# A change to a kernel

A Trainium2 kernel in raw Bass. Each change is traced through the code before it is run; then its result is given, and at the end why.

## The inputs

From the reference program:

~~~python
D_MODEL = 1024
BATCH = 1
SEQ = 256
DEPTH = 2
N_MIXERS = 2
SSM_EXPAND = 2
SSM_D_INNER = SSM_EXPAND * D_MODEL
SSM_HEADDIM = 64
SSM_N_HEADS = SSM_D_INNER // SSM_HEADDIM
SSM_N_GROUPS = 8
SSM_HEADS_PER_GROUP = SSM_N_HEADS // SSM_N_GROUPS
SSM_D_STATE = 128
SSM_CONV_K = 4
SSM_CHUNK = 128
SSM_CONV_DIM = SSM_D_INNER + 2 * SSM_N_GROUPS * SSM_D_STATE
SSM_IN_DIM = SSM_D_INNER + SSM_CONV_DIM + SSM_N_HEADS
ATTN_HEAD_DIM = 64
ATTN_N_HEADS = D_MODEL // (2 * ATTN_HEAD_DIM)
ATTN_V_DIM = 2 * ATTN_HEAD_DIM
ATTN_QKV_DIM = 3 * D_MODEL
ROT_DIM = ATTN_HEAD_DIM // 4
ROPE_THETA = 500000.0
Q_BLOCK = 128
MOE_GROUPS = 4
MOE_EXPERTS_PER_GROUP = 8
MOE_N_EXPERTS = MOE_GROUPS * MOE_EXPERTS_PER_GROUP
MOE_TOP_K = 2
MOE_D_FF = 512
MOE_BLOCK = 128
DEEPNORM_ALPHA = (2 * DEPTH) ** 0.25
DEEPNORM_BETA = (8 * DEPTH) ** -0.25
NORM_EPS = 1e-5
N_SSM_LAYERS = (DEPTH + N_MIXERS - 1) // N_MIXERS
N_ATTN_LAYERS = DEPTH // N_MIXERS
N_META = 16
EXPAND = 2
BLOCK = 128
def setup_inputs(seed=0):
    out = dict(first_inputs(seed))
    for name, value in second_inputs(seed + 1).items():
        if name != "x":
            out[name + "_2"] = value
    return out
def setup_inputs(seed=0):
    import zlib
    import numpy as np
    out = dict(_drawn_inputs(seed))
    spreads = {}
    factors = {'ssm_d': 5.437,
     'ssm_norm_w': 3.256,
     'attn_lam_k2': 3.53,
     'attn_subln_w': 5.825,
     'norm_g_2': 6.636,
     'mla_g_q_lat_2': 8.0,
     'mla_g_kv_lat_2': 8.0,
     'mla_g_qn_2': 8.0,
     'mla_g_kn_2': 8.0,
     'swa_g_qn_2': 8.0,
     'swa_g_kn_2': 8.0,
     'swa_sink_2': 8.0,
     'lru_b_a_2': 64.0,
     'lru_b_x_2': 63.924,
     'lru_conv_b_2': 8.0}
    for name, (base, spread) in spreads.items():
        noise = np.random.default_rng([zlib.crc32(name.encode()), seed]).standard_normal(out[name].shape)
        drawn = base * np.exp(spread * noise) if base else spread * noise
        out[name] = jnp.asarray(drawn.astype(out[name].dtype))
    for name, factor in factors.items():
        out[name] = (out[name] * factor).astype(out[name].dtype)
    return out
~~~

## The kernel

This version passes the check below. Parts that the changes do not touch are left out, as marked.

~~~python
import itertools
import math
from contextlib import ExitStack
import numpy as np
import concourse.bass as bass
from concourse import mybir
ALU = mybir.AluOpType
ACT = mybir.ActivationFunctionType
AXX = mybir.AxisListType.X
F32 = mybir.dt.float32
BF16 = mybir.dt.bfloat16
I32 = mybir.dt.int32
# ... lines 13 to 39 left out
    def __init__(self, sem, keys, after=None):
        self.sem, self.keys, self.raised, self.after = sem, list(keys), 0, after
# ... lines 42 to 46 left out
    def up(self, *key):
        assert self.keys[self.raised] == key, (self.keys[self.raised], key)
        assert not self.after or self.after.raised == len(self.after.keys)
        self.raised += 1
        return self.sem, 1
# ... lines 52 to 56 left out
    def up(self):
        self.n += 1
        return self.sem, 1
class Banks:
    def __init__(self, banks):
        self.banks, self.i, self.gone, self.at = list(banks), 0, {}, {}
    def take(self, key, gone):
        b = self.banks[self.i % len(self.banks)]
        self.i += 1
        before, self.gone[id(b)], self.at[key] = self.gone.get(id(b)), gone, b
        return b, before
# ... lines 68 to 76 left out
        self.gone[id(b)] = gone
# ... lines 78 to 81 left out
def bc(ap, axis, n):
    a = ap.unsqueeze(axis)
    s = list(a.shape)
    s[axis] = n
    return a.broadcast_to(s)
def area(t, at, shape):
    n = int(np.prod(shape))
    ap = t[:, at:at + n]
    if len(shape) == 2:
        ap = ap.rearrange("p (a b) -> p a b", a=shape[0])
    elif len(shape) == 3:
        ap = ap.rearrange("p (a b c) -> p a b c", a=shape[0], b=shape[1])
    elif len(shape) == 4:
        ap = ap.rearrange("p (a b c d) -> p a b c d", a=shape[0], b=shape[1], c=shape[2])
    return ap
# ... lines 97 to 105 left out
def build(nc, A, out):
    ctx = ExitStack()
    with ctx:
# ... lines 109 to 114 left out
        def then(before, *ranges):
            return Sig(before.sem, each(*ranges), before)
        ps = [ctx.enter_context(nc.psum_tensor(f"ps{i}", [128, 512], F32)) for i in range(8)]
        ring_t = sb("ring", [128, NSLOT, 4096])
        acum_rows = nc.dram_tensor("acum_rows", (32, 256), F32, kind="Internal").ap()
        cF = sb("cF", [128, 3, 128])
        ident, triu, triS = cF[:, 0, :], cF[:, 1, :], cF[:, 2, :]
# ... lines 122 to 124 left out
        ones = sb("ones", [128, 128])
# ... lines 126 to 133 left out
        xT, hm = xl[:, 0:3072].rearrange("p (k t) -> p k t", k=8), xl[:, 3072:4096]
# ... lines 135 to 138 left out
        work = sb("work", [128, 7680])
# ... lines 140 to 146 left out
        def hrows(t):
            return h[:, t, :] if t < 2 else hm
        def kview(k, n, n0=0, w=None):
            return lambda v: v[:, 0:k * n].rearrange("p (k n) -> p k n", k=k)[:, :, n0:n0 + (w or n)]
        def src(w, r0, r1, c0, c1):
            return w[r0:r1, c0:c1].rearrange("(k p) n -> p k n", p=128)
        def project(e, bout, lhs, rhs, ks, start=True, stop=True):
            ks = list(ks)
            for k in ks:
                i = e.matmul(bout, lhs(k), rhs(k), start=start and k == ks[0], stop=stop and k == ks[-1])
            return i
# ... lines 158 to 163 left out
        NORMS = [(s, t) for s in ("m0", "f0", "m1", "f1") for t in range(2)]
# ... lines 165 to 167 left out
        ln_out = Sig(sem("ln_out"), [k + (i,) for k in NORMS for i in range(2)])
# ... lines 169 to 173 left out
        dtA_in, acum_mm, dte_d, expa_e = (sig(n, range(1)) for n in ("dtA_in", "acum_mm", "dte_d", "expa_e"))
# ... lines 175 to 181 left out
        mm_S, S0_in = sig("mm_S", G8), sig("S0_in", G8)
# ... lines 183 to 209 left out
        sc_mm, sc_max, sc_exp = sig("sc_mm", H8, range(2)), sig("sc_max", H8), sig("sc_exp", H8, range(2))
# ... lines 211 to 214 left out
        spl_abs, spl_ln = then(dt_abs, range(1)), then(dt_ln, range(1))
        ZR = [(0, 2), (0, 0), (0, 1), (1, 2), (1, 0), (1, 1)]
        z_sq, z_var, z_rs = Sig(y_sq.sem, ZR, y_sq), Sig(y_var.sem, ZR, y_var), Sig(sem("z_rs"), ZR)
        mz_in, mzT_in = then(ygT_in, range(1)), then(cs_in, range(1))
        mx_in = then(mzT_in, range(1))
        z_in = Sig(y_norm.sem, ZR[1:], y_norm)
        z_mm = Sig(tr_y.sem, [k + (n,) for k in ZR for n in range(2 if k[0] or k[1] < 2 else 1)], tr_y)
        zT_in = Sig(gated.sem, [k + (n,) for k in ZR[1:] for n in range(2)], gated)
        lat_mm = Sig(out_mm.sem, each((2, 0, 1), range(2)), out_mm)
        lat_in, lat_m = then(mz_in, range(2), range(2)), then(off_in, (1, 0))
        kp_in, hm_zero = then(dtA_in, range(1)), then(sl_rs, range(1))
        cleared = then(hm_zero, range(1))
# ... lines 227 to 233 stand in the diff
        pk_in = Sig(sem("pk_in"), [k for k in pq_in.keys if k[0] < 5])
        pq_m, pk_m, kp_u = then(dte_d, range(4, 8)), then(e_sub, (4,)), sig("kp_u", range(4))
        NR = [(0, 0), (1, 0)] + [x for u in range(1, 8) for x in ([(0, u), (1, u)] if u <= 4 else [(0, u)])]
        nr_sq, nr_var, nr_rs, nr_in = (Sig(sem(n), NR) for n in ("nr_sq", "nr_var", "nr_rs", "nr_in"))
        TU = [(i, u, j) for i, u in NR for j in range(3 if u < 4 else 2)]
        tu_mm, tu_in = Sig(sem("tu_mm"), TU), Sig(sem("tu_in"), TU)
        es_mm = Sig(mm_seg.sem, [(u, j, t) for u in U8 for j in range(2) for t in range(2 if j else 3)], mm_seg)
        es_exp = then(nega_e, U8, range(2), range(3))
# ... lines 242 to 245 left out
        ev_mm, ev_in, mv_in = sig("ev_mm", U8, range(2)), sig("ev_in", U8, range(2)), then(acT_in, range(1, 4))
# ... lines 247 to 258 left out
        class Ring:
# ... lines 260 to 272 left out
            def view(self, *key):
                s = self.chunks[key][0]
                return xl[:, :] if s == NSLOT else ring_t[:, s, :]
# ... lines 276 to 280 left out
        ring = Ring()
# ... lines 282 to 358 left out
        gx, hx, hTx = area(big, 2048, (512,)), area(big, 2560, (512,)), area(big, 3072, (4, 128))
# ... lines 360 to 364 left out
        m = Arena(work, 7680)
# ... lines 366 to 368 left out
        oT = area(big, 0, (8, 256))
        qT = [area(big, 2048, (4, 256)), area(big, 3072, (4, 256))]
        kT = [area(ring_t[:, NSLOT - 1, :], i * 1024, (4, 256)) for i in range(2)]
        m = Arena(small, 704)
        m(32)
        zss, zrs = m(3, 2), m(4)
        s2 = [m(3, 2), m(3, 2)]
# ... lines 376 to 381 stand in the diff
        lat, junk = area(work, m.at, (3, 704)), area(work, m.at + 2112, (384,))
        sqb_q, uq = m(3, 2, 192), m(3, 2, 64)
        es, pt = [m(3, 272), m(3, 272)], [m(3, 272), m(3, 272)]
        RQ, RK = m(3, 2, 64), m(3, 2, 64)
        tail = ring_t[:, NSLOT - 2:NSLOT, :].rearrange("p s n -> p (s n)")
# ... lines 387 to 392 left out
        yT = area(big, 0, (16, 272))
        rt = lnb[:, :, :].rearrange("p a b -> p (a b)")
        squares = [sqb_q, area(rt, 576, (3, 2, 192))]
        cM, sM = area(rt, 0, (3, 32)), area(rt, 96, (3, 32))
        cS, sS = area(rt, 192, (3, 64)), area(rt, 384, (3, 64))
        m = Arena(work, 7680)
# ... lines 399 to 404 left out
        gate_b, up_b, th_b, row_b = ps[0], ps[1], ps[1], ps[2:4]
        def swt_b(p):
            return ps[0] if p else ps[1]
        macc = [[ps[4], ps[5]], [ps[6], ps[7]]]
        oacc = [[ps[2], ps[3]], [ps[7], ps[5]]]
        ab, eb, ob = Banks(ps), Banks(ps), Banks(ps)
        def tensor_warm(e, bank, n):
            for i in range(n):
                e.matmul(bank[:, :], identb, negU.rearrange("p a b -> p (a b)"), start=True, stop=True)
# ... lines 414 to 418 left out
        def tensor_in(e, g, part):
            i = g % 2
            wv = kview(8, 512)(ring.view("w", g))
# ... lines 422 to 443 left out
        def tensor_scan(e, g, part):
# ... lines 445 to 461 left out
            elif part == 1:
# ... lines 463 to 475 left out
                e.matmul(ps[6][:, 0:256], Bl, xde, start=True, stop=True).then_inc(*mm_S.up(g))
# ... lines 477 to 494 left out
        def tensor_out(e, k0, t, n):
# ... lines 496 to 503 left out
            wv = kview(8, 512)(ring.view("wo", k0, n))
            project(e, oacc[t][n][:, :], lambda k: ygT[:, k, t * 128:(t + 1) * 128], lambda k: wv[:, k - k0, :],
                    range(k0, k0 + 8), start=k0 == 0, stop=k0 == 8).then_inc(*out_mm.up(k0, t, n))
        def tensor_router(e, l, bank, turn, idle):
# ... lines 508 to 510 left out
            for t in range(2):
# ... lines 512 to 515 left out
                for n in range(2):
                    e.wait_ge(*ln_out(s, t, n))
# ... lines 518 to 529 left out
        def tensor_ranks(e, l, bank, counts, idle):
# ... lines 531 to 537 left out
            e.matmul(counts[:, 0:32], ones[:, :], mk[:, 1, :], start=False, stop=True).then_inc(*cnt_mm.up(l))
# ... lines 539 to 708 left out
        def tensor_qkv(e, hg, w, t, ks=range(8)):
# ... lines 710 to 715 left out
            wv = kview(8, 512)(ring.view("qkv", hg, w))
# ... lines 717 to 786 left out
        def tensor_attn_out(e, half, t, n):
# ... lines 788 to 794 left out
            wv = kview(4, 1024)(ring.view("ao", half))[:, :, n * 512:(n + 1) * 512]
# ... lines 796 to 801 left out
        def tensor_attention(e):
            for t in range(2):
                if t == 0:
                    tensor_warm(e, row_b[0], 12)
                for n in range(2):
                    e.wait_ge(*ln_out("f0", t, n))
# ... lines 808 to 814 left out
            e.matmul(ps[7][:, 0:2], ones[:, :], lp, start=True, stop=True).then_inc(*lam_mm.up(0))
# ... lines 816 to 857 left out
        def meta_proj(e, b, lhs, rhs, ks, cols, start=True, stop=True):
            ks = list(ks)
            for k in ks:
                j = k % 4
                i = e.matmul(b[32 * j:32 * j + 16, 0:cols], lhs(k), rhs(k), start=start and k < ks[0] + 4,
                             stop=stop and k > ks[-1] - 4)
            return i
        def mrows(u):
# ... lines 866 to 889 stand in the diff
            for j in range(n // 128):
                b, gone = eb.take(("lT", s, j), lT_in(s, j))
                if gone:
                    e.wait_ge(*gone)
                e.transpose(b[:, 256:272], lat[0:16, 2, a0 + j * 128:a0 + (j + 1) * 128], ident[0:16, 0:16])
            for j in range(n // 128):
                for t in range(2):
                    last = e.transpose(eb["lT", s, j][:, t * 128:(t + 1) * 128],
                                       lat[:, t, a0 + j * 128:a0 + (j + 1) * 128], ident)
                last.then_inc(*lT_mm.up(s, j))
        def tensor_rows(e, name, u, wv, cols, evict, evict_m, done):
            for t in range(3):
                b, gone = eb.take((name, u, t), evict(u, t) if t < 2 else evict_m(u))
                if gone:
                    e.wait_ge(*gone)
                if t < 2:
                    last = project(e, b[:, 0:cols], lambda k: xT[:, k, t * 128:(t + 1) * 128], wv, range(8))
                else:
                    last = meta_proj(e, b, lambda k: mzT[:, k, :], wv, range(8), cols)
                last.then_inc(*done.up(u, t))
        def tensor_proj_q(e, u):
# ... lines 911 to 933 left out
            else:
                if u % 2 == 0:
                    e.wait_ge(*ring("sq", u // 2 - 2))
                wv = kview(8, 512)(ring.view("sq", u // 2 - 2))
                o = (u % 2) * 256
                tensor_rows(e, "pq", u, lambda k: wv[:, k, o:o + 256], 256, pq_in, pq_m, pq_mm)
        def tensor_proj_kv(e, u):
# ... lines 941 to 959 left out
            elif u == 4:
                e.wait_ge(*ring("skv"))
                wv = kview(8, 512)(ring.view("skv"))
# ... lines 963 to 1054 left out
        def tensor_even_out(e, n, k0, t, part=None):
# ... lines 1056 to 1065 left out
            wv = kview(8, 512)(ring.view("eo", n, k0))
            cut = 6 if k0 else 4
            ks = range(8) if part is None else range(cut, 8) if part else range(cut)
            nt = 16 if t == 2 else 128
            first, final = k0 == 0 and ks[0] == 0, k0 == 8 and ks[-1] == 7
            if t == 2:
                last = meta_proj(e, b, lambda k: yT[:, k0 + k, 256:272], lambda k: wv[:, k, :], ks, 512, first, final)
            else:
                last = project(e, b[:, :], lambda k: yT[:, k0 + k, t * 128:t * 128 + nt], lambda k: wv[:, k, :], ks,
                               first, final)
            last.then_inc(*eo_mm.up(n, k0, t, part or 0))
            if k0 == 8 and n == 0 and part != 0:
                eb.give(b, eo_in(n, t))
        def tensor_even(e):
# ... lines 1080 to 1087 stand in the diff
                    b, gone = eb.take(("lat", t, c), lat_in(t, c) if t < 2 else lat_m(c))
                    if gone:
                        e.wait_ge(*gone)
                    if t == 2:
                        e.wait_ge(*ring("lat", c))
                    wv = kview(8, cols)(ring.view("lat", c))
# ... lines 1094 to 1112 stand in the diff
            tensor_turn_unit(e, 1, 0)
            for u in range(4):
                tensor_proj_q(e, u + 1)
                tensor_even_scores(e, u, 0)
                tensor_even_scores(e, u, 1)
                tensor_proj_kv(e, u + 1)
# ... lines 1119 to 1126 stand in the diff
                tensor_even_scores(e, u, 0)
                tensor_even_scores(e, u, 1)
                if u < 7:
                    tensor_proj_q(e, u + 1)
                if u == 7:
# ... lines 1132 to 1165 left out
        def tensor_odd_first(e, name, c0, c1):
            e.wait_ge(*ring("ow", 0))
            wv = kview(8, 512)(ring.view("ow", 0))
            done, gone_in, skip = (oc_mm, oc_in, 0) if name == "oc" else (og_mm, og_in, 16)
            d0 = max(c0, skip)
            for j in range(2):
# ... lines 1172 to 1178 left out
                if c1 == 272:
                    last.then_inc(*done.up(0, j))
        def tensor_odd_conv(e, cb):
            e.wait_ge(*ring("ow", cb))
            wv = kview(8, 512)(ring.view("ow", cb))
# ... lines 1184 to 1189 left out
        def tensor_odd_gate(e, cb):
            wv = kview(8, 512)(ring.view("ow", cb))
            for j in range(2):
# ... lines 1193 to 1195 left out
                project(e, b[:, 0:256], lambda k: wv[:, k, 256 + j * 128:256 + (j + 1) * 128],
                        lambda k: xT[:, k, 16:272], range(8)).then_inc(*og_mm.up(cb, j))
        def tensor_odd_gates(e, cb):
# ... lines 1199 to 1202 left out
            for i, (ki, j, r) in enumerate(each(range(2), range(2), range(2))):
# ... lines 1204 to 1206 left out
                c0 = 16 * r
                e.matmul(b[:, c0:272], wl[:, ki, r, (2 * cb + j) % 8, :], xc[cb % 2][:, j, c0:272], start=True,
                         stop=True).then_inc(*lr_mm.up(cb, i))
        def tensor_odd_out(e, k0, k1, n):
            c0 = k0 // 8 * 8
            e.wait_ge(*ring("oo", c0, n))
            if n == 0:
                e.wait_ge(*y_in(k1 // 2 - 1))
            wv = kview(8, 512)(ring.view("oo", c0, n))
            for nn, t, c, w in OUT:
# ... lines 1217 to 1224 left out
                if k0 != 8:
                    last.then_inc(*oo_mm.up(c0, n, t, c))
# ... lines 1227 to 1246 left out
        def tensor(e):
            e.wait_ge(*zeroed("ones"))
# ... lines 1249 to 1324 left out
        def scalar_mamba(e):
# ... lines 1326 to 1330 left out
            e.activation(t1, t1, ACT.Exp, scale=-1.0).then_inc(*as_.up())
# ... lines 1332 to 1337 left out
            e.activation(expa, acum, ACT.Exp).then_inc(*expa_e.up(0))
# ... lines 1339 to 1343 left out
            for g in range(8):
                e.wait_ge(*mm_cb(g))
                if g:
                    e.wait_ge(*mm_S(g - 1))
                e.copy(Bl, ps[1][:, 0:128]).then_inc(*Bl_in.up(g))
# ... lines 1349 to 1355 left out
                e.wait_ge(*mm_S(g))
                e.copy(S0, ps[6][:, 0:256]).then_inc(*S0_in.up(g))
                e.wait_ge(*gated(g))
                e.activation(xD[:, 0], yv[:, 0], ACT.Square, accum_out=ssq[:, 0:1]).then_inc(*as_.up())
                e.activation(xD[:, 1], yv[:, 1], ACT.Square, accum_out=ssq[:, 1:2]).then_inc(*y_sq.up(g))
# ... lines 1361 to 1364 left out
                e.activation(ygT[:, 2 * g, :], ps[4][:, 0:256], ACT.Copy, scale=C("norm_w", 2 * g)).then_inc(*as_.up())
                e.activation(ygT[:, 2 * g + 1, :], ps[4][:, 256:512], ACT.Copy,
                             scale=C("norm_w", 2 * g + 1)).then_inc(*ygT_in.up(g))
# ... lines 1368 to 1371 left out
            e.wait_ge(*z_rs(0, 2))
            e.activation(hm[0:16], hm[0:16], ACT.Copy, scale=mst[0:16, 0:1]).then_inc(*mz_in.up(0))
        def scalar_mixed(e, l, turn):
            for t in range(2):
                for n in range(2):
                    scalar_turned(e, f"m{l}", t, n, turn[n])
                if l == 0 and t == 0:
                    e.wait_ge(*z_mm(0, 2, 0))
                    for k in range(8):
                        e.activation(mzT[:, k, :], ps[6][:, k * 16:k * 16 + 16], ACT.Copy,
                                     scale=C("ng0", k)).then_inc(*(mzT_in.up(0) if k == 7 else as_.up()))
            e.wait_ge(*xT_in(f"m{l}", 1, 1))
            if l == 0:
                e.wait_ge(*zeroed("xT"))
# ... lines 1386 to 1400 left out
        def scalar_turned_w(e, l, p):
# ... lines 1402 to 1404 left out
            e.copy(SWT[:, p % 2, :, :], swt_b(p)[:, 0:256].rearrange("p (t n) -> p t n", t=2)).then_inc(*swt_in.up(l, p))
        def scalar_moe(e, l):
            e.copy(hb[:, 0], h[:, 0:2, :]).then_inc(*hb1_in.up(l))
# ... lines 1408 to 1410 left out
            e.copy(hb[:, 1], rest).then_inc(*hb2_in.up(l))
            for p in P16:
# ... lines 1413 to 1421 left out
                e.copy(hT, th_b[:, :].rearrange("p (f s) -> p f s", f=4)).then_inc(*hT_in.up(l, p))
# ... lines 1423 to 1432 left out
                e.copy(ys[:, 512:1024], row_b[1][:, :]).then_inc(*ys1.up(l, p))
            crowded(e, l, scalar_crowded, x_act, X_ACT, x_go_act, v)
        def scalar_qkv(e, hg, w, t):
            e.wait_ge(*qkv_mm(hg, w, t))
            e.copy((qs, ks_, vs_[hg])[w][:, t, :], ab["qkv", hg, w, t][:, :]).then_inc(*qkv_in.up(hg, w, t))
# ... lines 1438 to 1443 left out
        def scalar_scores(e, hd):
            i = hd % 2
            e.wait_ge(*sc_max(hd))
# ... lines 1447 to 1452 left out
        def scalar_turned_p(e, hd):
            e.wait_ge(*pT_mm(hd))
            e.copy(aT[hd % 2], ab["pT", hd][:, 0:384].rearrange("p (a b) -> p a b", a=3)).then_inc(*pT_in.up(hd))
        def scalar_values(e, hd):
            b = ab["av", hd]
            e.wait_ge(*av_mm(hd))
            e.copy(osb[:, hd % 4], b[:, 0:256].rearrange("p (t e) -> p t e", t=2)).then_inc(*as_.up())
            e.wait_ge(*as_())
            e.activation(b[:, 0:128], b[:, 0:128], ACT.Square, accum_out=ss[:, hd % 4, 0:1]).then_inc(*as_.up())
            e.activation(b[:, 128:256], b[:, 128:256], ACT.Square, accum_out=ss[:, hd % 4, 1:2]).then_inc(*av_in.up(hd))
        def scalar_subln(e, hg):
            for hp in range(2):
                e.wait_ge(*oT_mm(hg, hp))
                at = 4 * hg + 2 * hp
                e.activation(oT[:, at:at + 2, :], ab["oT", hg, hp][:, :].rearrange("p (h t) -> p h t", h=2),
                             ACT.Copy, scale=C("subln")).then_inc(*oT_in.up(hg, hp))
        def scalar_attention(e):
# ... lines 1470 to 1474 left out
            e.wait_ge(*ln_out("f0", 1, 1))
# ... lines 1476 to 1511 left out
                scalar_scores(e, hd + 1)
                scalar_turned_p(e, hd)
                scalar_values(e, hd)
            scalar_turned_p(e, 7)
            scalar_values(e, 7)
# ... lines 1517 to 1523 stand in the diff
            e.activation(yT[:, n, :], eb["eg", n][:, 0:272], ACT.Silu).then_inc(*eg_in.up(n))
        def two(b, a0):
            return b[:, a0:a0 + 256].rearrange("p (j d) -> p j d", j=2)
        def scalar_proj_q(e, u):
            for t in range(2 if u else 3):
                e.wait_ge(*pq_mm(u, t))
                b = eb["pq", u, t]
                if u < 4:
                    e.copy(UQ[:, t, :, :], b[:, 0:384].rearrange("p (j d) -> p j d", j=2)).then_inc(*pq_in.up(u, t))
                else:
                    e.copy(UQ[:, t, :, 0:128], two(b, 0)).then_inc(*pq_in.up(u, t))
        def scalar_proj_kv(e, u):
            for t in range(2 if u else 3):
# ... lines 1537 to 1539 left out
                e.copy(UK[:, t, :, 0:128], kv4[:, :, 0:128] if u < 4 else two(b, 0)).then_inc(*as_.up())
                e.copy(VM if t == 2 else vb[u % 2][:, t, :, :], kv4[:, :, 128:256] if u < 4 else two(b, 256)).then_inc(*pk_in.up(u, t))
        def scalar_norm(e, i, u):
# ... lines 1543 to 1553 left out
            e.activation(squares[i][:, 0:T, :, 0:D], (UQ, UK)[i][:, 0:T, :, 0:D], ACT.Square).then_inc(*nr_sq.up(i, u))
        def scalar_turned_unit(e, i, u):
            N, RR, M = ((QN, QR, QM), (KN, KR, KM))[i]
            n = 256 if 0 < u < 4 else 272
            for j in range(3 if u < 4 else 2):
                e.wait_ge(*tu_mm(i, u, j))
                b, to = eb["tu", i, u, j], N[u % 2][:, j, :] if j < 2 else RR[u % 2]
                if u == 0:
                    e.copy(M[:, j, :, :], b[:, 256:384].rearrange("p (u t) -> p u t", u=4)[:, :, 0:16]).then_inc(*as_.up())
                if i and j == 1 and 0 < u < 4:
                    e.wait_ge(*tu_in(1, 0, 2))
                    e.copy(N[u % 2][:, :, 256:272], M[:, 0:2, u, :]).then_inc(*as_.up())
                if i and j == 2 and 0 < u:
                    e.copy(RR[u % 2][:, 256:272], M[:, 2, u, :]).then_inc(*as_.up())
                e.copy(to[:, 0:n], b[:, 0:n]).then_inc(*tu_in.up(i, u, j))
        def scalar_even_scores(e, u, j):
            e.wait_ge(*es_max(u, j))
            for t in range(3):
                r, b = (mrows(j), eb["es", u, 0, 2]) if t == 2 else (slice(0, 128), eb["es", u, j, t])
                e.activation(es[j][r, t, :], b[r, 0:272], ACT.Exp, bias=mxn[j][r, t:t + 1],
                             scale=128 ** -0.5 if u >= 4 else 192 ** -0.5,
# ... lines 1575 to 1577 left out
        def scalar_even_turned_p(e, u, j):
            for kt in ((0, 1, 2) if u < 4 else (0, 2)):
                nk = 16 if kt == 2 else 128
                e.wait_ge(*tp_mm(u, j, kt))
                e.copy(pt[j][0:nk, kt, :], eb["tp", u, j, kt][0:nk, 0:272]).then_inc(*tp_a.up(u, j, kt))
        def scalar_latent_sums(e, t):
            for s, (a0, n) in enumerate(((0, 384), (384, 256))):
                e.wait_ge(*as_())
                i = e.activation(junk[:, 0:n], lat[:, t, a0:a0 + n], ACT.Square, scale=n ** -0.5,
                                 accum_out=s2[0][:, t, s:s + 1])
                i.then_inc(*(l_sq.up(t) if s else as_.up()))
        def scalar_latent(e, s):
            n, gname, dT = ((384, "gq", cqT), (256, "gkv", ckT))[s]
            for j in range(n // 128):
                e.wait_ge(*lT_mm(s, j))
                e.activation(dT[:, j, 0:272], eb["lT", s, j][:, 0:272], ACT.Copy, scale=C(gname, j)).then_inc(*lT_in.up(s, j))
        def scalar_even(e):
            e.copy(xT[:, :, 256:272], mzT[:, :, :]).then_inc(*mx_in.up(0))
# ... lines 1596 to 1598 left out
            e.wait_ge(*hm_zero(0))
            e.dma_start(hm[0:16], A["meta"]).then_inc(late, 16)
            e.dma_start(rt[:, 0:576], A["rope"]).then_inc(small_in, 16)
            e.wait_ge(*lat_m(0))
            scalar_latent_sums(e, 2)
# ... lines 1604 to 1610 stand in the diff
            scalar_gate(e, 0)
            scalar_gate(e, 1)
            scalar_latent(e, 0)
# ... lines 1614 to 1621 stand in the diff
            scalar_gate(e, 4)
            scalar_turned_unit(e, 1, 0)
            for u in range(4):
                scalar_proj_q(e, u + 1)
                scalar_even_scores(e, u, 0)
# ... lines 1627 to 1652 left out
            e.activation(spl, spl, ACT.Exp, scale=-1.0).then_inc(*as_.up())
# ... lines 1654 to 1668 left out
        def scalar_odd(e):
            scalar_odd_gate(e, 0)
            for cb in range(8):
# ... lines 1672 to 1681 left out
                for dst, scale, done in ((tt[i], spl, lt_in), (aa[i], sp3, la_in)):
                    for j, r in each(range(2), range(2)):
                        at = 16 * r + 2 * cb + j
                        a = e.activation(dst[:, j, r, 16 * r:272], rr[i][:, j, r, 16 * r:272], ACT.Tanh if done is lt_in else ACT.Exp,
                                         scale=scale[:, at:at + 1])
                        a.then_inc(*(done.up(cb) if j and r else as_.up()))
# ... lines 1688 to 1720 left out
        def vector_mamba(e):
# ... lines 1722 to 1738 left out
            e.tensor_tensor(dtA, dt, bc(nega, 1, 2), ALU.mult).then_inc(*dtA_in.up(0))
# ... lines 1740 to 1745 left out
            e.wait_ge(*expa_e(0))
            e.tensor_tensor(dte, dte, dt[:, 0, :], ALU.mult).then_inc(*vs.up())
            e.wait_ge(*vs())
            for g in range(8):
# ... lines 1750 to 1767 left out
                e.tensor_tensor(xD.rearrange("p t (h q) -> p t h q", h=4), x4,
                                bc(bc(R("ssm_d")[:, hs_], 1, 2), 3, 64), ALU.mult).then_inc(*xd_in.up(g))
                if g < 7:
                    vector_conv(e, g + 1, 0)
                if g == 0:
                    for t in range(2):
                        e.wait_ge(*mm_seg(t))
                        e.tensor_tensor(dec[:, t], ps[4 + t][:, :].rearrange("p (h l) -> p h l", h=4),
                                        bc(acum[:, t, hs_], 2, 128), ALU.subtract).then_inc(*dec_d.up(g, t))
# ... lines 1777 to 1790 left out
                e.tensor_tensor(xde.rearrange("p (h q) -> p h q", h=4),
                                ps[6][:, 0:256].rearrange("p (h q) -> p h q", h=4),
                                bc(expa[:, 1, hs_], 2, 64), ALU.mult).then_inc(*off_in.up(g))
# ... lines 1794 to 1805 left out
        def vector_residual(e, t, n, acc, done):
            hh = h[:, t, n * 512:(n + 1) * 512]
            e.wait_ge(*done(t, n))
            e.scalar_tensor_tensor(out=hh, in0=hh, scalar=ALPHA, in1=acc[n][:, :], op0=ALU.mult,
                                   op1=ALU.add).then_inc(*vs.up())
        def vector_stats(e, t, n):
            e.wait_ge(*vs())
            e.bn_stats(st[:, t, n, :], h[:, t, n * 512:(n + 1) * 512]).then_inc(*vs.up())
# ... lines 1814 to 1870 left out
        def vector_gates(e, l):
# ... lines 1872 to 1884 left out
            e.tensor_tensor(wg, tmp, bc(s4[:, :, 6], 2, 32), ALU.mult).then_inc(*vs.up())
            e.wait_ge(*vs())
            e.tensor_tensor(oh, oh, bc(s4[:, :, 7], 2, 32), ALU.mult).then_inc(*vs.up())
# ... lines 1888 to 1911 left out
        def vector_moe(e, l):
# ... lines 1913 to 1939 left out
            for p in P16:
# ... lines 1941 to 1958 left out
                e.tensor_copy(ys[:, 0:512], row_b[0][:, :]).then_inc(*ys0.up(l, p))
# ... lines 1960 to 1996 left out
        def vector_largest_score(e, hd):
# ... lines 1998 to 2004 left out
            e.tensor_scalar(mxs[i], mxs[i], -(64 ** -0.5), None, ALU.mult).then_inc(*sc_max.up(hd))
# ... lines 2006 to 2018 left out
        def vector_attention(e):
# ... lines 2020 to 2026 left out
            e.tensor_tensor(ang, bc(pf, 2, 8), bc(R("inv"), 1, 2), ALU.mult).then_inc(*vs.up())
# ... lines 2028 to 2056 left out
        def vector_subln(e, hg):
# ... lines 2058 to 2060 left out
            e.tensor_tensor(osb, osb, bc(ss, 3, 128), ALU.mult).then_inc(*sl_in.up(hg))
        def vector_meta_sum(e, x, dst, parts, done):
            for j, part in enumerate(parts):
# ... lines 2064 to 2068 left out
                    a = e.tensor_tensor(dst, x if j == 0 else dst, part, ALU.add)
                a.then_inc(*(done if done and j == 3 else vs.up()))
        def vector_rms_var(e, s, t):
            e.wait_ge(*z_sq(s, t))
            e.scalar_tensor_tensor(out=zrs[:, t:t + 1], in0=zss[:, t, 0:1], scalar=EPS2, in1=zss[:, t, 1:2], op0=ALU.add,
                                   op1=ALU.add).then_inc(*z_var.up(s, t))
# ... lines 2075 to 2087 stand in the diff
            e.tensor_scalar(s2[0][:, t, :], s2[0][:, t, :], EPS2, None, ALU.add).then_inc(*l_var.up(t))
        def vector_latent(e, t):
            e.wait_ge(*l_rs(t))
            if t < 2:
                e.wait_ge(*lat_in(t, 1))
            if t == 2:
                e.wait_ge(*cleared(0))
            for u in (range(4) if t == 2 else range(1)):
                r, to = (slice(0, 16), mrows(u)) if t == 2 else (slice(0, 128), slice(0, 128))
                e.tensor_copy(kp[to, t, :], lat[r, t, 640:704]).then_inc(*(kp_in.up(0) if t == 1 else vs.up()))
            for s, (a0, n) in enumerate(((0, 384), (384, 256))):
                e.tensor_scalar(lat[:, t, a0:a0 + n], lat[:, t, a0:a0 + n], s2[0][:, t, s:s + 1], None,
                                ALU.mult).then_inc(*(l_in.up(t) if s else vs.up()))
        def vector_norm(e, i, u):
            T = 2 if 0 < u < 4 else 3
            U, UR, ss2, sq = (x[:, 0:T] for x in (*((UQ, RQ), (UK, RK))[i], s2[0], squares[i]))
# ... lines 2104 to 2109 left out
            e.tensor_scalar(ss2, ss2, 1.0 / D, EPS2, ALU.mult, ALU.add).then_inc(*nr_var.up(i, u))
            e.wait_ge(*nr_rs(i, u))
            e.tensor_tensor(U[:, :, :, 0:D], U[:, :, :, 0:D], bc(ss2, 3, D), ALU.mult).then_inc(*vs.up())
            e.wait_ge(*vs())
            e.tensor_tensor(U[:, :, :, 0:D], U[:, :, :, 0:D], bc(bc(grow, 1, 2), 1, T), ALU.mult).then_inc(*vs.up())
# ... lines 2115 to 2134 left out
        def vector_even_scores(e, u, j):
            wide = u >= 4
            scale = 128 ** -0.5 if wide else 192 ** -0.5
# ... lines 2138 to 2142 left out
            if wide:
                snk = R("sink")[:, 2 * (u - 4) + j:2 * (u - 4) + j + 1]
                e.tensor_scalar(mxn[j], mxn[j], scale, snk, ALU.mult, ALU.max).then_inc(*vs.up())
# ... lines 2146 to 2152 left out
            else:
                e.tensor_scalar(mxn[j], mxn[j], -scale, None, ALU.mult).then_inc(*es_max.up(u, j))
# ... lines 2155 to 2164 left out
        def vector_values(e, u, j):
            hd = 2 * u + j
            e.wait_ge(*ev_mm(u, j))
            e.wait_ge(*eg_in(hd))
# ... lines 2169 to 2173 left out
        def vector_even_res(e, n, t):
            e.wait_ge(*eo_mm(n, 8, t, 1 if n == 0 and t < 2 else 0))
            hh, b = hrows(t)[:, n * 512:(n + 1) * 512], eb["eo", n, t]
# ... lines 2177 to 2182 left out
        def vector_even(e):
            def done(t, n):
                return last_mm(1, n, t)
            def meta_latents(c):
                a0, cols = ((0, 512), (512, 192))[c]
                e.wait_ge(*lat_mm(2, c))
# ... lines 2189 to 2211 stand in the diff
                vector_latent_var(e, t)
                vector_latent(e, t)
            vector_norm(e, 0, 0)
            vector_norm(e, 1, 0)
            for u in range(4):
# ... lines 2217 to 2321 left out
        def vector(e):
            e.memset(ones[:, :], 1.0).then_inc(*zeroed.up("ones"))
            e.memset(halves[:, :], -0.5).then_inc(*vs.up())
            e.memset(xT[:, :, 256:384], 0.0).then_inc(*zeroed.up("xT"))
# ... lines 2326 to 2339 left out
        def pool_rsqrt(e, x, before, done):
            n = halves[:, 0:int(np.prod(x.shape[1:]))]
            if len(x.shape) == 3:
                n = n.rearrange("p (a b) -> p a b", a=x.shape[1])
            e.wait_ge(*before)
            e.tensor_tensor(x, x, n[0:x.shape[0]], ALU.pow).then_inc(*done)
        def gpsimd(e):
# ... lines 2347 to 2355 left out
            for t in range(2):
                pool_rsqrt(e, rs_[:, t:t + 1], ln_var("m1", t), ln_rs.up("m1", t))
            pool_rsqrt(e, rs_[:, 0:1], ln_var("f1", 0), ln_rs.up("f1", 0))
            pool_rsqrt(e, zrs[:, 0:1], z_var(0, 0), z_rs.up(0, 0))
# ... lines 2360 to 2366 left out
            pool_rsqrt(e, rs_[:, 1:2], ln_var("f1", 1), ln_rs.up("f1", 1))
            pool_rsqrt(e, zrs[:, 1:2], z_var(0, 1), z_rs.up(0, 1))
            for t in (2, 0, 1):
                pool_rsqrt(e, s2[0][:, t, :], l_var(t), l_rs.up(t))
            for u in range(5):
# ... lines 2372 to 2383 stand in the diff
            for t in (2, 0, 1):
                pool_rsqrt(e, zrs[:, t:t + 1], z_var(1, t), z_rs.up(1, t))
            for cb in range(8):
                e.wait_ge(*lr_in(cb, 7))
                e.wait_ge(*oc_in(cb, 1))
                e.tensor_tensor(ii[cb % 2], ii[cb % 2], bc(xc[cb % 2], 2, 2), ALU.mult).then_inc(*ix_in.up(cb))
        def sync_load(e, w, *key):
            if ring.before(*key):
                e.wait_ge(*ring.before(*key))
            e.dma_start(ring.view(*key)[:, 0:w.shape[-1]], w).then_inc(ring(*key)[0], 16)
# ... lines 2394 to 2480 left out
def host_layout(I):
# ... lines 2482 to 2537 left out
    def rows(w, *cols):
# ... lines 2539 to 2595 left out
~~~

## The check

Each version is built for the chip and then run in the instruction-level simulator with its race detector on. The run must end, and the outputs must be finite and agree with the reference within bounds. A version can fail by a data race, a semaphore race, a deadlock, NaN or inf, wrong values, a read of memory that it has not written, or a refusal by the build. The simulator fills memory that was never written with NaN and refuses most reads of bytes that still belong to an earlier tile.

## Change 1, to the kernel above

~~~diff
--- before.py
+++ after.py
@@ -227,7 +227,8 @@
         l_sq, l_var, l_rs, l_in = (sig(n, (2, 0, 1)) for n in ("l_sq", "l_var", "l_rs", "l_in"))
         LT = [(0, 0), (0, 1), (0, 2), (1, 0), (1, 1)]
         lT_mm, lT_in = Sig(sem("lT_mm"), LT), Sig(sem("lT_in"), LT)
-        eg_mm, eg_in = then(mm_S, range(16)), then(expa_e, range(16))
+        rz_mm, rz_in = then(mm_S, range(2)), then(sc_max, range(2))
+        eg_mm, eg_in = then(rz_mm, range(16)), then(expa_e, range(16))
         PQ = [(u, t) for u in U8 for t in range(2 if 0 < u < 4 else 3)]
         pq_mm, pk_mm = Sig(mm_y.sem, PQ, mm_y), Sig(mm_off.sem, [k for k in PQ if k[0] < 5], mm_off)
         pq_in = Sig(sem("pq_in"), [(u, t) for u in U8 for t in range(2 if u else 3)])
@@ -376,6 +377,9 @@
         mxn, sm, esk = [m(3), m(3)], [m(3), m(3)], m(3)
         spl, sp2, sp3 = m(32), m(32), m(32)
         zt = [area(work, 4608 + t * 1024, (1024,)) for t in range(3)]
+        xTu = [area(work, 4608 + t * 1024, (8, 128)) for t in range(2)]
+        zdiag = [area(work, 6656 + t * 128, (128,)) for t in range(2)]
+        zjunk = [area(work, 2112 + i * 512, (512,)) for i in range(4)]
         m = Arena(work, 7680)
         kp = m(3, 64)
         cqT, ckT = m(3, 384), m(2, 384)
@@ -866,24 +870,37 @@
             return slice(32 * u, 32 * u + 16) if u < 4 else slice(0, 16)
         def tensor_rms(e, s, t):
             nt = (128, 128, 16)[t]
-            e.wait_ge(*z_in(s, t))
+            if s:
+                e.wait_ge(*z_in(s, t))
             for n in range(2):
                 b, gone = eb.take(("z", s, t, n), zT_in(s, t, n))
                 if gone:
                     e.wait_ge(*gone)
+                if s == 0:
+                    e.wait_ge(*ln_out("f1", t, n))
                 for k in range(4):
-                    last = e.transpose(b[:, k * 128:k * 128 + nt], zt[t][0:nt, (4 * n + k) * 128:(4 * n + k + 1) * 128],
+                    rows = zt[t] if s else h[:, t]
+                    last = e.transpose(b[:, k * 128:k * 128 + nt], rows[0:nt, (4 * n + k) * 128:(4 * n + k + 1) * 128],
                                        ident[0:nt, 0:nt])
                 last.then_inc(*z_mm.up(s, t, n))
-        def tensor_gate(e, n):
-            if n % 4 == 0:
-                e.wait_ge(*ring("eg", n // 4))
-            b, gone = eb.take(("eg", n), eg_in(n))
+        def tensor_gate(e, n, ks=range(8)):
+            if ks[0] == 0:
+                if n % 4 == 0:
+                    e.wait_ge(*ring("eg", n // 4))
+                b, gone = eb.take(("eg", n), eg_in(n))
+                if gone:
+                    e.wait_ge(*gone)
+            j, wv = n % 4, kview(8, 512)(ring.view("eg", n // 4))
+            last = project(e, eb["eg", n][:, 0:272], lambda k: wv[:, k, j * 128:(j + 1) * 128], lambda k: xT[:, k, 0:272],
+                           ks, start=ks[0] == 0, stop=ks[-1] == 7)
+            if ks[-1] == 7:
+                last.then_inc(*eg_mm.up(n))
+        def tensor_scale_rows(e, t):
+            b, gone = eb.take(("rz", t), rz_in(t))
             if gone:
                 e.wait_ge(*gone)
-            j, wv = n % 4, kview(8, 512)(ring.view("eg", n // 4))
-            project(e, b[:, 0:272], lambda k: wv[:, k, j * 128:(j + 1) * 128], lambda k: xT[:, k, 0:272],
-                    range(8)).then_inc(*eg_mm.up(n))
+            e.wait_ge(*z_in(0, t))
+            e.matmul(b[:, 0:128], ones[:, :], zdiag[t], start=True, stop=True).then_inc(*rz_mm.up(t))
         def tensor_latent(e, s):
             a0, n, dT = ((0, 384, cqT), (384, 256, ckT))[s]
             e.wait_ge(*l_in(1))
@@ -1080,8 +1097,10 @@
             e.wait_ge(*mzT_in(0))
             for t in (2, 0, 1):
                 if t == 0:
-                    tensor_warm(e, row_b[0], 17)
+                    tensor_warm(e, row_b[0], 4)
                     tensor_rms(e, 0, 0)
+                if t == 1:
+                    tensor_scale_rows(e, 0)
                 for c, (a0, cols) in enumerate(((0, 512), (512, 192))):
                     if t == 0 and c == 1:
                         tensor_rms(e, 0, 1)
@@ -1094,19 +1113,23 @@
                     if t < 2:
                         for n in range(2):
                             e.wait_ge(*zT_in(0, t, n))
-                            last = project(e, b[:, 0:cols], lambda k: xT[:, k, t * 128:(t + 1) * 128],
+                            last = project(e, b[:, 0:cols], lambda k: xTu[t][:, k, :],
                                            lambda k: wv[:, k, :], range(4 * n, 4 * n + 4), n == 0, n == 1)
                     else:
                         last = meta_proj(e, b, lambda k: mzT[:, k, :], lambda k: wv[:, k, :], range(8), cols)
                     last.then_inc(*lat_mm.up(t, c))
+                    if t == 1 and c == 0:
+                        tensor_scale_rows(e, 1)
             e.wait_ge(*mx_in(0))
+            e.wait_ge(*rz_in(1))
             tensor_gate(e, 0)
             tensor_gate(e, 1)
             tensor_latent(e, 0)
+            tensor_gate(e, 2, range(4))
             tensor_proj_q(e, 0)
             tensor_latent(e, 1)
+            tensor_gate(e, 2, range(4, 8))
             tensor_proj_kv(e, 0)
-            tensor_gate(e, 2)
             tensor_gate(e, 3)
             tensor_turn_unit(e, 0, 0)
             tensor_gate(e, 4)
@@ -1119,8 +1142,9 @@
                 tensor_even_turn_p(e, u, 0)
                 tensor_gate(e, 2 * u + 5)
                 tensor_even_turn_p(e, u, 1)
+                tensor_gate(e, 2 * u + 6, range(4))
                 tensor_even_values(e, u, (0, 1))
-                tensor_gate(e, 2 * u + 6)
+                tensor_gate(e, 2 * u + 6, range(4, 8))
                 tensor_turn_unit(e, 0, u + 1)
                 tensor_turn_unit(e, 1, u + 1)
             for u in range(4, 8):
@@ -1517,7 +1541,7 @@
             scalar_subln(e, 1)
         def scalar_square(e, s, t, n):
             e.wait_ge(*(eo_in(n, t) if s else ln_out("f1", t, n)))
-            e.activation(zt[t][:, n * 512:(n + 1) * 512], hrows(t)[:, n * 512:(n + 1) * 512], ACT.Square, scale=1.0 / 32,
+            e.activation(zt[t][:, n * 512:(n + 1) * 512] if s else zjunk[2 * t + n], hrows(t)[:, n * 512:(n + 1) * 512], ACT.Square, scale=1.0 / 32,
                          accum_out=zss[:, t, n:n + 1]).then_inc(*(z_sq.up(s, t) if n else as_.up()))
         def scalar_gate(e, n):
             e.wait_ge(*eg_mm(n))
@@ -1604,7 +1628,9 @@
             for t in range(2):
                 for c, (a0, cols) in enumerate(((0, 512), (512, 192))):
                     e.wait_ge(*lat_mm(t, c))
-                    e.copy(lat[:, t, a0:a0 + cols], eb["lat", t, c][:, 0:cols]).then_inc(*lat_in.up(t, c))
+                    e.wait_ge(*z_rs(0, t))
+                    e.activation(lat[:, t, a0:a0 + cols], eb["lat", t, c][:, 0:cols], ACT.Copy,
+                                 scale=zrs[:, t:t + 1]).then_inc(*lat_in.up(t, c))
                 e.wait_ge(*lat_in(t, 1))
                 e.wait_ge(*l_sq(0 if t else 2))
                 scalar_latent_sums(e, t)
@@ -1614,8 +1640,8 @@
             scalar_proj_q(e, 0)
             scalar_latent(e, 1)
             scalar_norm(e, 0, 0)
+            scalar_gate(e, 2)
             scalar_proj_kv(e, 0)
-            scalar_gate(e, 2)
             scalar_norm(e, 1, 0)
             scalar_gate(e, 3)
             scalar_turned_unit(e, 0, 0)
@@ -2075,13 +2101,20 @@
         def vector_rms_rows(e, s, t):
             e.wait_ge(*z_rs(s, t))
             e.tensor_scalar(zt[t], hrows(t), zrs[:, t:t + 1], None, ALU.mult).then_inc(*z_in.up(s, t))
+        def vector_rms_scaled(e, t):
+            e.wait_ge(*rz_mm(t))
+            e.tensor_tensor(xT[:, :, 128 * t:128 * t + 128], xTu[t], bc(eb["rz", t][:, 0:128], 1, 8),
+                            ALU.mult).then_inc(*rz_in.up(t))
+        def vector_rms_diag(e, t):
+            e.wait_ge(*z_rs(0, t))
+            e.tensor_scalar(zdiag[t], ident, zrs[:, t:t + 1], None, ALU.mult).then_inc(*z_in.up(0, t))
         def vector_rms_turned(e, s, t):
             gname, nt = ("ng0", "ng1")[s], (128, 128, 16)[t]
             c0 = 128 * t if s == 0 else (16, 144, 0)[t]
             for n in range(2):
                 e.wait_ge(*z_mm(s, t, n))
-                e.tensor_tensor(xT[:, 4 * n:4 * n + 4, c0:c0 + nt],
-                                eb["z", s, t, n][:, :].rearrange("p (k t) -> p k t", k=4)[:, :, 0:nt],
+                o = xT[:, 4 * n:4 * n + 4, c0:c0 + nt] if s else xTu[t][:, 4 * n:4 * n + 4, :]
+                e.tensor_tensor(o, eb["z", s, t, n][:, :].rearrange("p (k t) -> p k t", k=4)[:, :, 0:nt],
                                 bc(C(gname, 4 * n, 4), 2, nt), ALU.mult).then_inc(*zT_in.up(s, t, n))
         def vector_latent_var(e, t):
             e.wait_ge(*l_sq(t))
@@ -2189,23 +2222,25 @@
                 vector_meta_sum(e, None, lat[0:16, 2, a0:a0 + cols],
                                 [eb["lat", 2, c][32 * j:32 * j + 16, 0:cols] for j in range(4)], lat_m.up(c))
             vector_ln(e, "f1", 0, macc[0], done)
+            vector_rms_turned(e, 0, 0)
             vector_residual(e, 1, 0, macc[1], done)
             vector_stats(e, 1, 0)
+            vector_residual(e, 1, 1, macc[1], done)
+            vector_stats(e, 1, 1)
             vector_rms_var(e, 0, 0)
-            vector_residual(e, 1, 1, macc[1], done)
-            vector_rms_rows(e, 0, 0)
-            vector_stats(e, 1, 1)
-            vector_rms_turned(e, 0, 0)
             vector_ln_var(e, "f1", 1)
             vector_ln_gain(e, "f1", 1)
             vector_ln_bias(e, "f1", 1)
             for a in (mxn[0], mxn[1], sm[0], sm[1]):
                 e.memset(a, 1.0).then_inc(*vs.up())
+            vector_rms_turned(e, 0, 1)
+            vector_rms_diag(e, 0)
+            vector_rms_var(e, 0, 1)
             meta_latents(1)
-            vector_rms_var(e, 0, 1)
-            vector_rms_rows(e, 0, 1)
-            vector_rms_turned(e, 0, 1)
             meta_latents(0)
+            vector_rms_diag(e, 1)
+            vector_rms_scaled(e, 0)
+            vector_rms_scaled(e, 1)
             vector_latent_var(e, 2)
             vector_latent(e, 2)
             for t in range(2):
@@ -2372,12 +2407,12 @@
                 T = 2 if 0 < u < 4 else 3
                 if u:
                     pool_rsqrt(e, s2[0][:, 0:T], nr_var(0, u), nr_rs.up(0, u))
+                else:
+                    pool_rsqrt(e, s2[0], nr_var(0, 0), nr_rs.up(0, 0))
                 if u < 4:
                     e.wait_ge(*kp_in(0))
                     e.wait_ge(*pk_mm(u, T - 1))
                     e.tensor_copy(UK[:, 0:T, :, 128:192], bc(kp[:, 0:T], 2, 2)).then_inc(*kp_u.up(u))
-                if not u:
-                    pool_rsqrt(e, s2[0], nr_var(0, 0), nr_rs.up(0, 0))
                 pool_rsqrt(e, s2[0][:, 0:T], nr_var(1, u), nr_rs.up(1, u))
             for u in range(5, 8):
                 pool_rsqrt(e, s2[0], nr_var(0, u), nr_rs.up(0, u))
~~~

### Trace

1. The hunks in order.
- Signals: `rz_mm` is chained on `mm_S`, `rz_in` on `sc_max`, and `eg_mm` on `rz_mm`.
- Buffers in `work`: `xTu` at 4608 and 5632, `zdiag` at 6656 and 6784, `zjunk` at 2112, 2624, 3136 and 3648.
- `tensor_rms`: for s=0 it transposes `h` itself after `ln_out`.
- `tensor_gate` splits over k, and `tensor_scale_rows` is new.
- `tensor_even`: warm count 17 to 4, two scale rows, lat projections from `xTu`, split gates 2 and 2u+6.
- `scalar_square`: writes `zjunk`. The lat copy becomes a scaled activation, and gate 2 moves before `scalar_proj_kv`.
- Vector: scaled and diag helpers, turned into `xTu`, new order in `vector_even`.
- Pool: the first rsqrt moves before the `kp_u` copy.

2. Signal chains. Tensor raises `mm_S`, then `rz_mm(0)`, `rz_mm(1)`, then `eg_mm(0)`; both scale rows are issued before gate 0, so `up`'s assertion on `after` holds. Vector raises `sc_max` in attention, then `rz_in` 0 and 1. `z_in` keys (0,0), (0,1) are raised by diag 0 then diag 1. `zT_in` goes (0,0,0), (0,0,1), (0,1,0), (0,1,1), matching `ZR[1:]`. `lat_m` still rises 1 then 0. Whether an unseen signal also chains on `sc_max` lies in left-out lines.

3. Banks from `eb`, starting at ps[0]: lat(2,0)=0, lat(2,1)=1, z(0,0)=2,3, lat(0,0)=4, z(0,1)=5,6, lat(0,1)=7, rz0=0, lat(1,0)=1, rz1=2, lat(1,1)=3, eg0=4, eg1=5, lT(0)=6,7,0, eg2=1. Can z(0,1) on ps[5] and ps[6] overwrite `macc` before the residuals read it? It waits `ln_out("f1", 1, n)`, which vector raises after `vector_residual(e, 1, 1, ...)`. lat(0,1) on ps[7] follows it. z(0,0) on ps[2], ps[3] waits `ln_out("f1",0,n)`, behind the last MoE matmuls, which consumed `ys`. rz0 waits `lat_m(0)`, and rz1 waits `zT_in(0,0,0)`. Closed.

4. Does the new order cycle? Vector finishes ln(f1,0) and waits `z_mm(0,0,n)`; tensor needs only `ln_out("f1",0,n)` and the lat(2,c) products. Vector then does both residuals, raises `z_var(0,0)`, and then ln_var(f1,1). Pool waits in the order z_var(0,0), ln_var(f1,1), z_var(0,1), which agrees. Vector turned(0,1) needs tensor past lat(0,0), whose `zT_in(0,0,1)` is already up. Next come diag 0, var(0,1), meta 1, meta 0, diag 1, scaled 0 and scaled 1. rz0 needs `lat_m(0)` and `z_in(0,0)`, both raised earlier; rz1 needs `z_in(0,1)`, raised before scaled 0. Scalar's lat copy waits `z_rs(0,t)`, which pool gives without scalar beyond its squares. No cycle in the printed lines; pool's lines 2360 to 2366 are left out.

5. `zjunk` against `lat`. The arena gives kp 0–192, cqT 192–1344, ckT 1344–2112, so lat is 2112–4224 and junk 4224–4608. `zjunk` 2112–4160 lies on lat. lat[:,0] (2112–2816) is written after `z_rs(0,0)`, hence after z_sq(0,0), so squares 0 and 1 are done. lat[:,1] (2816–3520) meets `zjunk[2]`, and waits `z_rs(0,1)`. lat[0:16,2] is written by vector meta sums; were these free to meet `zjunk[2]`, `zjunk[3]`? `vector_rms_var(e, 0, 1)` now stands before `meta_latents(1)` and waits `z_sq(0,1)`. Scalar is a strict FIFO as the Trainium skill's PSUM page states, and the n=1 signal already covered the n=0 accumulator output. Rows 16 up of lat[:,2] now hold finite squares; transposes and kp copies read rows 0:16 only. Closed.

6. What MoE data lay in `work` 2112–3136 when square (0,0) starts? That square waits only for token tile 0's `ln_out`, while tensor may still be in tile 1's last matmuls. The MoE layout is left out, so this stays a residual risk.

7. `xTu` and `zdiag`. After lat's base, sqb_q, uq, es, pt and RQ run 2112–3264, –3648, –5280, –6912, –7296. `zdiag` ends at 6912, the start of RQ. es and pt are written in the score phase, after `es_max`, which is after scaled 1 on vector and after tensor's lat reads. Same-engine read after write: scaled(0) reads `xTu[0]` behind `rz_mm(0)`, and tensor had waited `zT_in(0,0,1)` before it. scaled(1) waits `rz_mm(1)`, issued after lat(1,0), which waited both `zT_in(0,1,n)`. The required semaphore chain exists in both cases.

8. Operands and values. `zdiag` is ident times a per-partition scale; ones-transposed times it puts z_t in column t on all 128 rows. `bc(...,1,8)` gives [128,8,128], with one PSUM input and SBUF output, legal for vector. The lat product has tokens on partitions, so `scale=zrs[:, t:t+1]` matches; scaling after the linear product equals scaling before it. `xT` columns 0:256 are complete at `rz_in(1)`, awaited before gate 0; columns 256:272 come through `mx_in`.

9. Split gates. Gate 2's first half runs `start=True, stop=False` on k 0..3 in bank 1. Then proj_q takes 2,3,4 and lT(1) takes 5,6, and the second half continues with start False in bank 1. Nobody touches bank 1 between them, so `first_mm` cannot clear it. pk(0,·) then takes 7, 0 and 1; pk(0,2) waits `eg_in(2)`. Scalar would deadlock with gate 2 behind proj_kv, but it has moved ahead. In the loop (u=0, 1, 2, 3: gates 6, 8, 10, 12) only the value banks lie between the halves, and the ring wait at n=8 and 12 happens in the first half. `eg_mm` rises once, in order.

10. Pool: rsqrt(0,0) waits `nr_var(0,0)`, which needs scalar norm(0,0), issued before gate 2 and proj_kv. No printed line makes it need `kp_u(0)`. With the old order pool waited for pk_mm(0,2) first; neither order forms a cycle. `kp_u` and `nr_rs` have their own semaphores.

11. Weighing: every traced line closes. The riskiest new access is `zjunk` over lat, closed by `vector_rms_var(e, 0, 1)` standing before `meta_latents(1)` and by the `z_rs(0, t)` wait. The left-out MoE layout and pool lines carry the remaining risk. The forecast is a pass.

Verdict before the run: it passes the check (chance of passing: 79 in 100).

### Result

The version passed the check. It also gave the right result on a Trainium2 chip.

## Why change 1 passed

A near version deadlocked:

~~~text
DeadlockException: Deadlock detected!
simulate(): machine quiescent with 65 timeline(s) still parked — deadlock:
  core 0 I-11380: parked on SemWait { wait: SyncWait { sync_type: semaphore, id: 238, ant_name: Some("es_max"), wait_mode: sem_ge_imm, wait_value: Some(1), wait_reg: None }, receive_overhead_ns: 8 }
  core 0 I-12064: parked on SemWait { wait: SyncWait { sync_type: semaphore, id: 233, ant_name: Some("nr_var"), wait_mode: sem_ge_imm, wait_value: Some(3), wait_reg: None }, receive_overhead_ns: 35 }
[cut]
~~~

From that version to this one:

~~~diff
--- before.py
+++ after.py
@@ -1134,5 +1134,4 @@
             tensor_turn_unit(e, 0, 0)
             tensor_gate(e, 4)
-            tensor_gate(e, 5, range(4))
             tensor_turn_unit(e, 1, 0)
             for u in range(4):
@@ -1142,5 +1141,5 @@
                 tensor_proj_kv(e, u + 1)
                 tensor_even_turn_p(e, u, 0)
-                tensor_gate(e, 2 * u + 5, range(8) if u else range(4, 8))
+                tensor_gate(e, 2 * u + 5)
                 tensor_even_turn_p(e, u, 1)
                 tensor_gate(e, 2 * u + 6, range(4))
~~~

The change could most easily have broken where a gate is split. `tensor_gate` takes its `eb` bank in the first half, and `eg_in(n)`, which frees that bank, can rise only after the second half. `Banks.take` rotates over eight banks, so the eighth take after the first half waits for `eg_in(n)`. If that take stands before the second half on the tensor queue, the queue waits on itself.

The passing version keeps the gaps short. Gate 2 has five takes between its halves: three for `pq` and two for `lT`. Gates 2u+6 have only `tensor_even_values(e, u, (0, 1))` between theirs. Gate 5 is whole: `tensor_gate(e, 2 * u + 5)`.

The near version opened gate 5 with `tensor_gate(e, 5, range(4))` before `tensor_turn_unit(e, 1, 0)`. Its second half came after `tensor_even_turn_p(e, 0, 0)`. The bodies that take these banks are left out, but by the key lists of `tu_mm`, `pq_mm` and `es_mm` the first takes between them are three `tu` takes, two `pq` takes for unit 1, and the three `es` takes of scores (0, 0). The third of those is the eighth take and needs `eg_in(5)`. `es_max(0, 0)` then never rises, which fits the park at `es_max` 1. The park at `nr_var` 3, the key (0, 1), is likely the pool waiting behind it. The message does not name the bank. The rule comes from the code.

The trace in hindsight. Step 9 decided it: it counts the banks taken between gate 2's halves (2, 3, 4, then 5, 6) and sees that `pk(0,2)` comes back to bank 1 and needs `eg_in(2)`. Step 5 omits that `scalar_latent_sums(e, 2)` and `vector_latent` read all rows of `lat[:, 2]`. Columns 0 to 640 are 3520–4160, inside `zjunk[2]` and `zjunk[3]`, so they are written. Steps 2, 4, 6 and 10 rested partly on left-out lines; the pass settles the doubts of 2, 4 and 6 for this version. Step 10's remark that the old pool order forms no cycle was not run with the new tensor and scalar order. The loop count in step 9 rests on the left-out body of `tensor_even_values`.

To carry over. When an accumulation over a rotating bank is split in two on one queue, count every bank take between the halves. If the take that returns to the open bank comes before the second half, the queue waits on itself.
